# A change to a kernel

A Trainium2 kernel in raw Bass. Each change is traced through the code before it is run; then its result is given, and at the end why.

## The inputs

From the reference program:

~~~python
D_MODEL = 1024
BATCH = 1
SEQ = 256
DEPTH = 2
GRID_W = 64
CTX_LEN = 256
ROPE_BASE = 10000.0
NORM_EPS = 1e-6
LB_FLOOR = 1e-30
Q_BLOCK = 128
CHUNK = 64
GLA_HEADS = 4
GLA_DK = 32
GLA_DV = 64
GLA_GATE_RANK = 16
GLA_GATE_NORM = 16.0
HG_HEADS = 4
HG_DIM = 64
MLA_HEADS = 4
MLA_Q_RANK = 192
MLA_KV_RANK = 128
MLA_NOPE = 64
MLA_ROPE = 32
MLA_DV = 64
DIFF_HEADS = 4
DIFF_DQK = 32
DIFF_DV = 64
PEER_HEADS = 8
PEER_NKEYS = 128
PEER_N_EXPERTS = PEER_NKEYS * PEER_NKEYS
PEER_DQ = 256
PEER_TOPK = 16
TOKEN_BLOCK = 128
GLA_COLS = (GLA_HEADS * GLA_DK, GLA_HEADS * GLA_DK, GLA_HEADS * GLA_DV, GLA_HEADS * GLA_DV, GLA_GATE_RANK, GLA_GATE_RANK)
HG_COLS = (HG_HEADS * HG_DIM,) * 5
MLA_COLS = (MLA_Q_RANK, MLA_KV_RANK, MLA_ROPE)
DIFF_COLS = (DIFF_HEADS * 2 * DIFF_DQK, DIFF_HEADS * 2 * DIFF_DQK, DIFF_HEADS * DIFF_DV)
MIXER_COLS = (sum(GLA_COLS), sum(HG_COLS), sum(MLA_COLS), sum(DIFF_COLS))
IN_COLS = sum(MIXER_COLS)
~~~

The reference program's inputs, by name, type and shape:

~~~text
x: float32 [1, 256, 1024]
c: float32 [1, 1024]
ctx: float32 [1, 256, 1024]
c_ctx: float32 [1024]
ada_w: float32 [2, 1024, 6144]
ada_b: float32 [2, 6144]
norm_mix_g: float32 [2, 1024]
norm_ffn_g: float32 [2, 1024]
w_in: float32 [2, 1024, 3200]
w_out: float32 [2, 1024, 1024]
gla_gate_w: float32 [2, 2, 16, 128]
gla_gate_b: float32 [2, 2, 128]
gla_norm_g: float32 [2, 64]
hgrn_lb_raw: float32 [2, 256]
hgrn_norm_g: float32 [2, 64]
mla_q_norm_g: float32 [2, 192]
mla_kv_norm_g: float32 [2, 128]
mla_w_uq: float32 [2, 192, 384]
mla_w_ukv: float32 [2, 128, 512]
diff_lambda: float32 [2, 4, 32]
diff_norm_g: float32 [2, 64]
peer_wq: float32 [2, 1024, 2048]
peer_keys: float32 [2, 8, 2, 128, 128]
peer_u: float32 [2, 16384, 1024]
peer_v: float32 [2, 16384, 1024]
final_norm_g: float32 [1024]
~~~

## The kernel

This version passes the check below. Parts that the changes do not touch are left out, as marked.

~~~python
from contextlib import ExitStack
import math
import numpy as np
import concourse.bass as bass
from concourse import mybir
F32 = mybir.dt.float32
F32R = mybir.dt.float32r
U32 = mybir.dt.uint32
I32 = mybir.dt.int32
ALU = mybir.AluOpType
ACT = mybir.ActivationFunctionType
AX = mybir.AxisListType.X
P = 128
# ... lines 14 to 16 left out
DC = D_MODEL // P
CTX = 256
SEQ = 256
T = CTX + SEQ
TT = T // P
DEPTH = 2
# ... lines 23 to 25 left out
GLA_GATE_NORM = 16.0
HG_CHUNKS = 2
LB_FLOOR = 1e-30
DV = 64
HEADS = 4
MLA_Q, MLA_KV, MLA_NOPE, MLA_ROPE = 192, 128, 64, 32
MLA_DQ = MLA_NOPE + MLA_ROPE
DIFF_DQK = 32
# ... lines 34 to 36 left out
HZ = 8
CQ0, CQ1, CKV = 12, 13, 14
DQ, DK = 15, 17
FM = 19
SILU_CHUNKS = 6
TMC = 3 * HEADS * DV
KR0, GZ0 = 64, 96
LEVELS = [64, 32, 16, 8, 4, 2, 1]
NL = len(LEVELS)
HALF = P // 2
# ... lines 47 to 51 left out
PH = 8
NKEY = 128
TOPK = 16
# ... lines 55 to 57 left out
SMALL = 2.0 ** -40
UP = 2.0 ** 60
class Chain:
    def __init__(self, sem):
        self.sem, self.n = sem, 0
# ... lines 63 to 68 left out
def f32(ap):
    return ap.bitcast(F32)
def product(nc, out, w, x, start, stop):
    nc.tensor.matmul(out, w[0], x[0], start=start, stop=False)
    nc.tensor.matmul(out, w[0], x[1], start=False, stop=False)
    return nc.tensor.matmul(out, w[1], x[0], start=False, stop=stop)
def bc(ap, axis, n):
    ap = ap.unsqueeze(axis)
    shape = list(ap.shape)
    shape[axis] = n
    return ap.to_broadcast(shape)
# ... lines 80 to 84 left out
def build(nc, d, out):
    ctx = ExitStack()
    layer_sems = []
    def sem(name):
        layer_sems.append(nc.alloc_semaphore(name=name))
        return layer_sems[-1]
# ... lines 91 to 94 left out
    def sb(st, name, shape, dt=F32):
        return st.enter_context(nc.sbuf_tensor(name, shape, dt))
    with ctx:
        ps = ctx.enter_context(nc.psum_tensor("ps", [P, 8, BANK], F32))
        xT = sb(ctx, "xT", [P, DC, T])
        mods = [sb(ctx, f"mod{l}", [P, 6 * DC, 2]) for l in range(DEPTH)]
        ident = sb(ctx, "ident", [P, P])
        ones = sb(ctx, "ones", [P, P])
# ... lines 103 to 111 left out
        cvec = sb(ctx, "cvec", [P, DC, 2])
        silu_c = sb(ctx, "silu_c", [P, DC, 2])
        sel = sb(ctx, "sel", [P, 2])
        onecol = sb(ctx, "onecol", [P, 1])
# ... lines 116 to 127 stand in the diff
                tag = f"ada{l}_{first}"
                self.slab = sb(st, f"{tag}_slab", [P, 2, DC, BANK])
                self.bias = sb(st, f"{tag}_bias", [P, 4 * n])
                self.row = sb(st, f"{tag}_row", [P, 2, BANK])
            def load(self, sp, i):
                c = self.first + i
                if i == 0:
                    sp.dma_start(self.bias[:], d["ada_b"][self.l, :, 4 * c:4 * (c + self.n)]).then_inc(ada_bias_in, 16)
                if i >= 2:
                    sp.wait_ge(ada_row_mm, self.chunks0 + i - 1)
# ... lines 138 to 151 stand in the diff
                        mm = nc.tensor.matmul(ps[32 * q:32 * q + 2, self.banks[i % 2], :], silu_c[:, k, :], self.slab[:, i % 2, k, :],
                                              start=(half == 0), stop=(half == 1))
                mm.then_inc(ada_row_mm, 1)
                if i:
                    self.columns(pe, i - 1)
            def columns(self, pe, i):
                pe.wait_ge(ada_row_ev, self.chunks0 + i + 1)
                for j in range(4):
                    o = 2 * (4 * i + j)
                    mm = nc.tensor.matmul(ps[:, self.banks[2], o:o + 2], self.row[:, i % 2, j * P:(j + 1) * P], sel[:],
                                          start=True, stop=True)
                mm.then_inc(ada_col_mm, 1)
            def evac(self, act, i):
                act.wait_ge(ada_row_mm, self.chunks0 + i + 1)
                if i >= 2:
                    act.wait_ge(ada_col_mm, self.chunks0 + i - 1)
                nc.scalar.activation(self.row[:, i % 2, :], ps[:, self.banks[i % 2], :], ACT.Copy).then_inc(ada_row_ev, 1)
            def add_bias(self, dve):
# ... lines 170 to 176 stand in the diff
            sel_in = sem("sel_in")
            c_done = sem("c_done")
            const = [(xT, d["xT"]), (ident, d["ident"]), (mean64, d["mean64"]), (rotp, d["rotp"]),
                     (cosT, d["cosT"]), (sinT, d["sinT"]), (mask, d["mask"]), (maskd, d["maskd"]), (iota, d["iota"])]
            with ExitStack() as st:
# ... lines 182 to 197 left out
                    def _(pe):
                        pe.wait_ge(c_done, 1)
                        pe.wait_ge(sel_in, 16)
                        for i in range(n):
                            ada.rows(pe, i)
                        ada.columns(pe, n - 1)
                    @block.scalar
                    def _(act):
                        act.wait_ge(c_in, 16)
                        nc.scalar.activation(silu_c[:], cvec[:], ACT.Silu).then_inc(c_done, 1)
                        for i in range(n):
                            ada.evac(act, i)
                    @block.vector
                    def _(dve):
                        ada.clear(dve)
                        nc.vector.memset(ones[:], 1.0)
                        nc.vector.memset(meanD[:], 1.0 / D_MODEL)
                        nc.vector.memset(onecol[:], 1.0)
                        nc.vector.memset(epscol[:], EPS)
                        ada.add_bias(dve)
        def phase_norm(name, gain, mod, which, lo, dst, parts=None, turned=None):
# ... lines 219 to 223 left out
            with ExitStack() as st:
# ... lines 225 to 227 left out
                with nc.Block() as block:
                    @block.sync
                    def _(sp):
                        sp.dma_start(g[:], gain).then_inc(g_in, 16)
# ... lines 232 to 293 left out
                    def _(pool):
                        if which is None:
                            return
                        for k in range(0, DC, 2):
# ... lines 298 to 311 stand in the diff
                wl = sb(st, f"proj_wl{l}", [P, 2, DC, P], F32R)
# ... lines 313 to 341 stand in the diff
                                cols = slice((n % 2) * TMC // 2, (n % 2 + 1) * TMC // 2)
                                t = slice((n // 2) * P, (n // 2 + 1) * P)
                                mm = product(nc, ps[:, n, 0:TMC // 2], (hp[0][:, k, t], hp[1][:, k, t]),
# ... lines 345 to 347 left out
                            if k < DC - 1:
# ... lines 349 to 492 stand in the diff
            xj = range(1 if t0 else 0, 2)
# ... lines 494 to 496 left out
            zeroed, tot_done, pool_arg, pool_q, x_ready = (
                sem(f"scan_{x}{l}") for x in ("zeroed", "tot_done", "pool_arg", "pool_q", "x_ready"))
            heads = [(0, GLA_DK * h, GLA_DK) for h in range(4)] + [(1 + h // 2, 64 * (h % 2), 64) for h in range(4)]
            first = [0, 2, 3, 4]
            RB = 6
            EN = 2 * (NU + 2)
            with ExitStack() as st:
# ... lines 504 to 539 left out
                with nc.Block() as block:
# ... lines 541 to 553 left out
                    def _(dve):
# ... lines 555 to 584 left out
                        def gather(pr):
                            for u, unit in enumerate(UNITS):
                                for m in range(2):
# ... lines 588 to 600 left out
                                    for j, (dr, i) in enumerate(unit):
                                        L = LEVELS[i]
# ... lines 603 to 683 left out
                    def _(pe):
# ... lines 685 to 744 left out
                        def output(pr):
# ... lines 746 to 749 left out
                            for t in range(t0, TT):
# ... lines 751 to 758 left out
                                for j, (s, part, o) in enumerate(parts):
                                    for m in range(2):
                                        h = 2 * pr + m
                                        sco = sc[:, h % 4, t, :] if part is None else joined(h % 4, part)[:, o:o + P]
                                        mm = nc.tensor.matmul(ps[64 * m:64 * m + 64, 6 + pr % 2, t * P:(t + 1) * P],
                                                              tm[:, s, h * DV:(h + 1) * DV], sco,
                                                              start=(j == 0), stop=(j == len(parts) - 1))
                            mm.then_inc(o_mm, 1)
                        for pr in range(4):
                            scores(pr)
# ... lines 769 to 775 stand in the diff
            (loaded, sq_done, sum_done, n_done, qk_mm, qk_ev, rot_mm, rot_ev, prep_done, lam_e, lam_x, s_done, nm_done, exp_done,
             diag_done, t_done, ptc_done, pv_done, oev_done, root_done) = (
                sem(f"attn_{x}{l}") for x in ("loaded", "sq_done", "sum_done", "n_done", "qk_mm", "qk_ev", "rot_mm", "rot_ev",
# ... lines 779 to 784 left out
            with ExitStack() as st:
# ... lines 786 to 802 left out
                mx = sb(st, f"smax{l}", [P, c0[-1]])
# ... lines 804 to 809 stand in the diff
                with nc.Block() as block:
                    @block.sync
                    def _(sp):
                        sp.dma_start(wq[:, 0], d["w_uq"][l, 0:P]).then_inc(loaded, 16)
                        sp.dma_start(wq[0:64, 1], d["w_uq"][l, P:MLA_Q]).then_inc(loaded, 16)
                        sp.dma_start(wkv[:], d["w_ukv"][l]).then_inc(loaded, 16)
                        sp.dma_start(gq[:, 0:1], d["g_q0"][l]).then_inc(loaded, 16)
# ... lines 817 to 822 stand in the diff
                        nc.scalar.activation(sq[0:64, 1, lo:], fm[0:64, CQ1, lo:], ACT.Square)
                        nc.scalar.activation(sq[:, 2], fm[:, CKV, :], ACT.Square).then_inc(sq_done, 1)
                        act.wait_ge(lam_e, 1)
                        nc.scalar.activation(lame[:], lame[:], ACT.Exp).then_inc(lam_x, 1)
                        act.wait_ge(sum_done, 1)
                        for j, (width, a) in enumerate(((MLA_Q, lo), (MLA_KV, 0))):
                            nc.scalar.activation(rs[:, j, a:], ps[:, j, a:], ACT.Sqrt, scale=1.0 / width,
                                                 bias=epscol[:]).then_inc(root_done, 1)
# ... lines 831 to 839 left out
                        def exps(n):
                            for c in range(ncomp[n]):
# ... lines 842 to 846 left out
                                scale = (MLA_DQ if n < HEADS * nt else DIFF_DQK) ** -0.5
                                nc.scalar.activation(pr[:, n % 2, c, 0:ns], ps[:, 2 * (n % 2) + c, 0:ns], ACT.Exp, scale=scale,
                                                     bias=nm[:, j:j + 1], accum_out=rsum[:, j:j + 1]).then_inc(exp_done, 1)
# ... lines 850 to 855 left out
                        def evac(h):
                            act.wait_ge(pv_done, nt * (h + 1))
                            p0 = 64 * (h % 2)
                            nc.scalar.activation(mix[p0:p0 + 64, 4 + h // 2, lo:], ps[p0:p0 + 64, 6 + h % 2, lo:], ACT.Copy).then_inc(oev_done, 1)
                        exps(0)
                        exps(1)
                        for n in range(NUN):
                            turned(n)
                            if n + 2 < NUN:
# ... lines 865 to 870 stand in the diff
                        pe.wait_ge(sq_done, 1)
                        nc.tensor.matmul(ps[:, 0, lo:], ones[:], sq[:, 0, lo:], start=True, stop=False)
                        nc.tensor.matmul(ps[:, 0, lo:], ones[0:64, :], sq[0:64, 1, lo:], start=False, stop=True)
                        nc.tensor.matmul(ps[:, 1, :], ones[:], sq[:, 2], start=True, stop=True).then_inc(sum_done, 1)
# ... lines 875 to 890 left out
                        for n, (rows, x) in enumerate(rots):
                            if n == 5:
                                pe.wait_ge(qk_ev, HEADS)
                            if n >= 2:
                                pe.wait_ge(rot_ev, n - 1)
                            nc.tensor.matmul(ps[rows, 4 + n % 2, 0:SEQ], rotp[rows, rows], x, start=True, stop=True).then_inc(rot_mm, 1)
                        pe.wait_ge(prep_done, 1)
# ... lines 898 to 903 stand in the diff
                                    pe.wait_ge(exp_done, c0[n - 1])
                                if h < HEADS:
# ... lines 906 to 935 left out
                        for n in range(NUN):
                            turn(n)
                            if n + 2 < NUN:
# ... lines 939 to 944 stand in the diff
                        def step(ins):
                            dve_chain(dve, ins)
                        dve.wait_ge(loaded, 7 * 16)
                        step(nc.vector.tensor_tensor(lamp[:], lamr[:, 0:4:2], lamr[:, 1:4:2], ALU.mult))
                        nc.vector.tensor_reduce(lame[:], lamp[:], AX, ALU.add).then_inc(lam_e, 1)
# ... lines 950 to 970 left out
                        def maxima(n):
                            ns = keys_of[n]
                            scale = (MLA_DQ if n < HEADS * nt else DIFF_DQK) ** -0.5
# ... lines 974 to 978 left out
                        def diagonals(n):
                            for c in range(ncomp[n]):
# ... lines 981 to 986 left out
                                    nc.vector.tensor_scalar(dg[:, n % 2, c], ident[:], rinv[:, j:j + 1], None, ALU.mult).then_inc(diag_done, 1)
# ... lines 988 to 997 stand in the diff
                                maxima(n + 2)
        def phase_post(l, lo, fm, mix, ada_part):
            lam_init = 0.8 - 0.6 * math.exp(-0.3 * l)
            chunks = [0, 1, 2, 3, 6, 7]
            loaded, sq_done, sum_done, root_done = (sem(f"post_{x}{l}") for x in ("loaded", "sq_done", "sum_done", "root_done"))
# ... lines 1003 to 1008 left out
                    def _(sp):
                        sp.dma_start(g[:], d["g_head"][l]).then_inc(loaded, 16)
                        if ada:
                            for i in range(ada.n):
                                ada.load(sp, i)
# ... lines 1014 to 1035 left out
                        def step(ins):
                            dve_chain(dve, ins)
# ... lines 1038 to 1051 left out
        def add_gated(l, k, which, src, lo, hi=T):
# ... lines 1053 to 1073 left out
                    def _(sp):
                        for c in range(DC):
                            if c >= RW:
                                sp.wait_ge(lo_done, c - RW + 1)
                            sp.dma_start(slab[:, c % RW], d["w_out"][l, c]).then_inc(w_in[c % RW], 16)
# ... lines 1079 to 1100 left out
                    def _(pool):
                        for c in range(DC):
                            pool.wait_ge(hi_done, c + 1)
                            nc.gpsimd.tensor_tensor(wl[:, c % 2], slab[:, c % RW], f32(wh[:, c % 2]), ALU.subtract).then_inc(lo_done, 1)
                    @block.vector
                    def _(dve):
                        for k in range(DC):
                            dve.wait_ge(xhi_done, k + 1)
                            nc.vector.tensor_tensor(xl[:, k, :], mix[:, k, lo:], f32(xh[:, k, :]), ALU.subtract).then_inc(xlo_done, 1)
                        for c in range(DC):
                            dve.wait_ge(mm_done, c + 1)
                            add_gated(l, c, 2, ps[:, c % 4, :], lo).then_inc(ev_done, 1)
        def phase_route(l, lo, hp, ada_part, sparse, eid, eidT, gate, iT=None, jT=None, gT=None):
# ... lines 1114 to 1234 left out
                    def _(pool):
                        for c in range(HP):
                            pool.wait_ge(hi_done, c + 1)
                            nc.gpsimd.tensor_tensor(wl[:, c % 2], slab[:, c % RW], f32(wh[:, c % 2]), ALU.subtract).then_inc(lo_done, 1)
                    @block.vector
                    def _(dve):
                        def step(ins):
                            dve_chain(dve, ins)
# ... lines 1243 to 1397 left out
        def phase_stream(l, lo, hp, hT):
# ... lines 1399 to 1402 left out
            NS = PH * TOPK
            R = 18
            AHEAD = 32
# ... lines 1406 to 1459 left out
                    def _(sp):
                        for c in range(HP):
                            if c >= RW:
                                sp.wait_ge(lo_done, c - RW + 1)
                            sp.dma_start(slab[:, c % RW], d["w_pq"][l, c]).then_inc(w_in[c % RW], 16)
                            if c == 0:
                                sp.dma_start(kT[:], d["keysT"][l]).then_inc(k_in, 16)
# ... lines 1467 to 1583 left out
                        def evac(t):
                            act.wait_ge(quad_mm, 32 * (t + 1))
                            for half in range(2):
                                nc.scalar.activation(hT[:, t, half * BANK:(half + 1) * BANK], ps[:, 6 + half, :],
                                                     ACT.Copy).then_inc(acc_ev, 1)
# ... lines 1589 to 1596 left out
                        def step(ins):
                            dve_chain(dve, ins)
# ... lines 1599 to 1688 left out
        def phase_mixed(l, hp, hT, eid, eidT, gate):
# ... lines 1690 to 1692 left out
            NS = PH * TOPK
# ... lines 1694 to 1942 left out
        for l in range(DEPTH):
            last_layer = l == DEPTH - 1
            lo = CTX if last_layer else 0
            with ExitStack() as st:
                mix = sb(st, f"mix{l}", [P, DC, T])
                with ExitStack() as st1:
# ... lines 1949 to 1963 stand in the diff
                nt = 2
                own = [sb(st, f"h2_{x}{l}", [P, DC, T - CTX], F32R) for x in ("hi", "lo")]
                hT = sb(st, f"hT{l}", [P, nt, D_MODEL])
                if last_layer:
                    hp = [(CTX, T, *own)]
# ... lines 1969 to 1973 left out
                else:
                    eid, eidT = (sb(st, f"{x}{l}", [P, nt, PH * TOPK], U32) for x in ("eid", "eidT"))
                    gate = sb(st, f"gate{l}", [P, nt, PH * TOPK])
                    with ExitStack() as st1:
                        iT, jT, gT = (sb(st1, f"{x}T{l}", [P, T - CTX]) for x in "ijg")
                        with ExitStack() as st2:
                            hp = [(0, CTX, *(sb(st2, f"h2c_{x}{l}", [P, DC, CTX], F32R) for x in ("hi", "lo"))), (CTX, T, *own)]
# ... lines 1981 to 1994 left out
                def _(sp):
                    sp.dma_start(out, y[:, :, CTX:T]).then_inc(stored, 16)
                    sp.wait_ge(stored, 16)
# ... lines 1998 to 2077 left out
~~~

## The check

Each version is built for the chip and then run in the instruction-level simulator with its race detector on. The run must end, and the outputs must be finite and agree with the reference within bounds. A version can fail by a data race, a semaphore race, a deadlock, NaN or inf, wrong values, a read of memory that it has not written, or a refusal by the build. The simulator fills memory that was never written with NaN and refuses most reads of bytes that still belong to an earlier tile.

## Change 1, to the kernel above

~~~diff
--- before.py
+++ after.py
@@ -116,12 +116,13 @@
         epscol = sb(ctx, "epscol", [P, 1])
         dve_chain = Chain(ctx.enter_context(nc.semaphore("dve_chain")))
         ada_slab_in = [ctx.enter_context(nc.semaphore(f"ada_slab_in{r}")) for r in range(2)]
-        ada_bias_in, ada_zeroed, ada_row_mm, ada_row_ev, ada_col_mm = (
-            ctx.enter_context(nc.semaphore(f"ada_{x}")) for x in ("bias_in", "zeroed", "row_mm", "row_ev", "col_mm"))
+        ada_bias_in, ada_zeroed, ada_row_mm, ada_row_ev, ada_col_mm, ada_added = (
+            ctx.enter_context(nc.semaphore(f"ada_{x}")) for x in ("bias_in", "zeroed", "row_mm", "row_ev", "col_mm", "added"))
         ada_before = [0, 0]
         class AdaPart:
             def __init__(self, st, l, first, n, banks):
                 self.l, self.first, self.n, self.banks = l, first, n, banks
+                self.single = banks[0] == banks[1]
                 self.chunks0, self.part = ada_before
                 ada_before[0] += n
                 ada_before[1] += 1
@@ -138,14 +139,16 @@
                 src = d["ada_w"][self.l, :, c * BANK:(c + 1) * BANK].rearrange("(k p) n -> p k n", p=P)
                 sp.dma_start(self.slab[:, i % 2], src).then_inc(ada_slab_in[i % 2], 16)
             def clear(self, dve):
-                for r in range(2):
-                    nc.vector.memset(ps[:, self.banks[r], :], 0.0).then_inc(ada_zeroed, 1)
+                for r in range(1 if self.single else 2):
+                    zeroed = nc.vector.memset(ps[:, self.banks[r], :], 0.0)
+                zeroed.then_inc(ada_zeroed, 1)
             def rows(self, pe, i):
                 pe.wait_ge(ada_slab_in[i % 2], 16 * ((self.chunks0 + i) // 2 + 1))
-                if i < 2:
-                    pe.wait_ge(ada_zeroed, 2 * self.part + i + 1)
+                ahead = 1 if self.single else 2
+                if i < ahead:
+                    pe.wait_ge(ada_zeroed, self.part + 1)
                 else:
-                    pe.wait_ge(ada_row_ev, self.chunks0 + i - 1)
+                    pe.wait_ge(ada_row_ev, self.chunks0 + i + 1 - ahead)
                 for half in range(2):
                     for q in range(4):
                         k = 4 * half + q
@@ -170,7 +173,8 @@
                 dve.wait_ge(ada_bias_in, 16 * (self.part + 1))
                 dve.wait_ge(ada_col_mm, self.chunks0 + self.n)
                 got = ps[:, self.banks[2], 0:8 * self.n].rearrange("p (n v) -> p n v", v=2)
-                nc.vector.tensor_tensor(mods[self.l][:, 4 * self.first:4 * (self.first + self.n)], got, bc(self.bias[:], 2, 2), ALU.add)
+                nc.vector.tensor_tensor(mods[self.l][:, 4 * self.first:4 * (self.first + self.n)], got, bc(self.bias[:], 2, 2), ALU.add)\
+                    .then_inc(ada_added, 1)
         def phase_start(l, first, n):
             loaded = sem("consts_loaded")
             c_in = sem("c_in")
@@ -298,14 +302,18 @@
                             pool.wait_ge(hi_done, k + 1)
                             for a, b, hi, low in parts:
                                 nc.gpsimd.tensor_tensor(low[:, k, :], dst[:, k, a:b], f32(hi[:, k, :]), ALU.subtract)
-        def phase_proj(l, lo, hp, fm, tm):
-            RW = 4
+        def phase_proj(l, lo, hp, fm, tm, hk, cum, mix):
+            RW = 3
             NT = 2 * TT
+            order = [HZ, HZ + 1, HZ + 2, HZ + 3, CQ1] + [c for c in range(FM) if c not in (HZ, HZ + 1, HZ + 2, HZ + 3, CQ1)]
             w_in = [sem(f"proj_w_in{l}_{r}") for r in range(RW)]
             t_in = [sem(f"projt_w_in{l}_{r}") for r in range(2)]
             hi_done, lo_done, mm_done, ev_done, thi_done, tlo_done, tmm_done, tend = (
                 sem(f"proj_{x}{l}") for x in ("hi", "lo", "mm", "ev", "thi", "tlo", "tmm", "tend"))
+            loaded, z_done, z_read, e_ready, e_done, f_ready, l_done = (
+                sem(f"gates_{x}{l}") for x in ("loaded", "z_done", "z_read", "e_ready", "e_done", "f_ready", "l_done"))
             own = [lo if c in (0, 1, 2, 3, HQ, HQ + 1, GQ, CQ0, DQ, DQ + 1) else 0 for c in range(FM)]
+            Z_AT, GATE_AT = 6, 5
             with ExitStack() as st:
                 slab = sb(st, f"proj_slab{l}", [P, RW, DC, P])
                 wh = sb(st, f"proj_wh{l}", [P, 2, DC, P], F32R)
@@ -313,29 +321,50 @@
                 tslab = sb(st, f"proj_tslab{l}", [P, 2, TMC])
                 th = sb(st, f"proj_th{l}", [P, 2, TMC], F32R)
                 tl = sb(st, f"proj_tl{l}", [P, 2, TMC], F32R)
+                lg = sb(st, f"lg{l}", [P, 6, T])
+                e, r = mix[:, 0:4, :], mix[:, 4:8, :]
+                spare = tm.rearrange("p a n -> p (a n)").rearrange("p (a n) -> p a n", n=T)
+                m, ea = spare[:, 0:4, :], spare[:, 4:6, :]
+                a = sb(st, f"gate_a{l}", [P, 2, T])
+                wg = sb(st, f"gate_w{l}", [P, 2, P])
+                bg = sb(st, f"gate_b{l}", [P, 2])
+                lbr = sb(st, f"lb_raw{l}", [P, DEPTH, HG_CHUNKS])
+                lbe = sb(st, f"lb_exp{l}", [P, DEPTH, HG_CHUNKS])
+                lbs = sb(st, f"lb_sum{l}", [P, 4, HG_CHUNKS])
                 with nc.Block() as block:
                     @block.sync
                     def _(sp):
-                        for c in range(FM):
-                            if c >= RW:
-                                sp.wait_ge(lo_done, c - RW + 1)
-                            sp.dma_start(slab[:, c % RW], d["w_fm"][l, c]).then_inc(w_in[c % RW], 16)
+                        for p, c in enumerate(order):
+                            if p >= RW:
+                                sp.wait_ge(lo_done, p - RW + 1)
+                            sp.dma_start(slab[:, p % RW], d["w_fm"][l, c]).then_inc(w_in[p % RW], 16)
+                            if p == RW - 1:
+                                sp.dma_start(wg[GZ0:P], d["gate_w"][l]).then_inc(loaded, 16)
+                                sp.dma_start(bg[:], d["gate_b"][l]).then_inc(loaded, 16)
+                                sp.dma_start(lbr[:], d["lb_raw"]).then_inc(loaded, 16)
                         for k in range(DC):
                             if k >= 2:
                                 sp.wait_ge(tlo_done, k - 1)
                             sp.dma_start(tslab[:, k % 2], d["w_tm"][l, :, k, :]).then_inc(t_in[k % 2], 16)
                     @block.tensor
                     def _(pe):
-                        for c in range(FM):
-                            pe.wait_ge(lo_done, c + 1)
-                            if c >= 4:
-                                pe.wait_ge(ev_done, c - 3)
-                            a = own[c]
+                        for p, c in enumerate(order):
+                            pe.wait_ge(lo_done, p + 1)
+                            if p >= 4:
+                                pe.wait_ge(ev_done, p - 3)
+                            x = own[c]
                             for k in range(DC):
-                                mm = product(nc, ps[:, c % 4, 0:T - a], (wh[:, c % 2, k, :], wl[:, c % 2, k, :]),
-                                             (hp[0][:, k, a:T], hp[1][:, k, a:T]), k == 0, k == DC - 1)
+                                mm = product(nc, ps[:, p % 4, 0:T - x], (wh[:, p % 2, k, :], wl[:, p % 2, k, :]),
+                                             (hp[0][:, k, x:T], hp[1][:, k, x:T]), k == 0, k == DC - 1)
                             mm.then_inc(mm_done, 1)
+                            if p == Z_AT:
+                                pe.wait_ge(loaded, 48)
+                                pe.wait_ge(ev_done, order.index(CQ1) + 1)
+                                for k in range(2):
+                                    nc.tensor.matmul(ps[:, 4 + k, :], wg[GZ0:P, k, :], fm[GZ0:P, CQ1, :],
+                                                     start=True, stop=True).then_inc(z_done, 1)
                         pe.wait_ge(ev_done, FM)
+                        pe.wait_ge(z_read, 1)
                         for k in range(DC):
                             pe.wait_ge(tlo_done, k + 1)
                             for n in range(NT):
@@ -349,144 +378,125 @@
                                 mm.then_inc(tmm_done, 1)
                     @block.scalar
                     def _(act):
-                        def evac(c):
-                            act.wait_ge(mm_done, c + 1)
-                            a = own[c]
-                            nc.scalar.activation(fm[:, c, a:T], ps[:, c % 4, 0:T - a], ACT.Silu if c < SILU_CHUNKS else ACT.Copy,
+                        def evac(p):
+                            act.wait_ge(mm_done, p + 1)
+                            c = order[p]
+                            x = own[c]
+                            nc.scalar.activation(fm[:, c, x:T], ps[:, p % 4, 0:T - x], ACT.Silu if c < SILU_CHUNKS else ACT.Copy,
                                                  scale=GLA_DK ** -0.5 if c == GQ else 1.0).then_inc(ev_done, 1)
-                        for c in range(FM):
-                            act.wait_ge(w_in[c % RW], 16 * (c // RW + 1))
-                            if c >= 2:
-                                act.wait_ge(mm_done, c - 1)
-                            nc.scalar.activation(wh[:, c % 2], slab[:, c % RW], ACT.Copy).then_inc(hi_done, 1)
-                            if c:
-                                evac(c - 1)
+                        for p in range(FM):
+                            act.wait_ge(w_in[p % RW], 16 * (p // RW + 1))
+                            if p >= 2:
+                                act.wait_ge(mm_done, p - 1)
+                            nc.scalar.activation(wh[:, p % 2], slab[:, p % RW], ACT.Copy).then_inc(hi_done, 1)
+                            if p:
+                                evac(p - 1)
+                            if p == GATE_AT + 2:
+                                act.wait_ge(e_ready, 1)
+                                nc.scalar.activation(lbe[:], lbe[:], ACT.Exp).then_inc(e_done, 1)
+                                act.wait_ge(e_ready, 2)
+                                nc.scalar.activation(e, e, ACT.Exp).then_inc(e_done, 1)
+                            if p == GATE_AT + 4:
+                                act.wait_ge(e_ready, 3)
+                                nc.scalar.activation(ea, ea, ACT.Exp).then_inc(e_done, 1)
+                                act.wait_ge(e_done, 3)
+                                nc.scalar.activation(ea, ea, ACT.Ln, bias=onecol[:], scale=1.0).then_inc(l_done, 1)
                         evac(FM - 1)
                         for k in range(DC):
                             act.wait_ge(t_in[k % 2], 16 * (k // 2 + 1))
                             if k >= 2:
                                 act.wait_ge(tmm_done, k - 1)
                             nc.scalar.activation(th[:, k % 2], tslab[:, k % 2], ACT.Copy).then_inc(thi_done, 1)
+                            if k == 1:
+                                act.wait_ge(f_ready, 1)
+                                nc.scalar.activation(r, r, ACT.Ln).then_inc(l_done, 1)
                     @block.vector
                     def _(dve):
-                        for c in range(FM):
-                            dve.wait_ge(hi_done, c + 1)
-                            nc.vector.tensor_tensor(wl[:, c % 2], slab[:, c % RW], f32(wh[:, c % 2]), ALU.subtract).then_inc(lo_done, 1)
+                        def step(ins):
+                            dve_chain(dve, ins)
+                        def gates():
+                            dve.wait_ge(loaded, 48)
+                            step(nc.vector.tensor_tensor(lbs[:, 0], lbr[:, 0], lbr[:, 1], ALU.max))
+                            nc.vector.tensor_tensor(lbe[:], lbr[:], bc(lbs[:, 0], 1, DEPTH), ALU.subtract).then_inc(e_ready, 1)
+                            dve.wait_ge(ev_done, 4)
+                            nc.vector.tensor_scalar(e, fm[:, HZ:HZ + 4, :], -1.0, 80.0, ALU.mult, ALU.min).then_inc(e_ready, 1)
+                            yield
+                            for k in range(2):
+                                dve.wait_ge(z_done, k + 1)
+                                step(nc.vector.tensor_scalar(a[:, k], ps[:, 4 + k, :], bg[:, k:k + 1], None, ALU.add))
+                            yield
+                            nc.vector.scalar_tensor_tensor(out=ea, in0=a[:], scalar=-1.0, in1=a[:],
+                                                           op0=ALU.mult, op1=ALU.min).then_inc(e_ready, 1)
+                            yield
+                            dve.wait_ge(e_done, 1)
+                            step(nc.vector.tensor_tensor(lbs[:, 0], lbe[:, 0], lbe[:, 1], ALU.add))
+                            step(nc.vector.reciprocal(lbs[:, 1], lbs[:, 0]))
+                            step(nc.vector.tensor_tensor(lbe[:], lbe[:], bc(lbs[:, 1], 1, DEPTH), ALU.mult))
+                            nc.vector.tensor_copy(lbs[:, 0], lbe[:, 0]).then_inc(z_read, 1)
+                            for i in range(1, l + 1):
+                                dve.wait_ge(z_read, 1)
+                                step(nc.vector.tensor_tensor(lbs[:, 0], lbs[:, 0], lbe[:, i], ALU.add))
+                            dve.wait_ge(z_read, 1)
+                            step(nc.vector.tensor_tensor(lbs[:, 1], lbs[:, 0], lbe[:, 0], ALU.subtract))
+                            step(nc.vector.tensor_scalar(lbs[:, 2], lbs[:, 1], -1.0, 1.0, ALU.mult, ALU.add))
+                            step(nc.vector.tensor_scalar(lbs[:, 3], lbs[:, 1], LB_FLOOR, None, ALU.max))
+                            yield
+                            dve.wait_ge(e_done, 2)
+                            step(nc.vector.tensor_scalar(r, e, 1.0, None, ALU.add))
+                            yield
+                            for j in range(4):
+                                step(nc.vector.reciprocal(r[:, j], r[:, j]))
+                                yield
+                            for j in range(4):
+                                c = j % 2
+                                nc.vector.scalar_tensor_tensor(out=hk[:, j], in0=e[:, j], scalar=lbs[:, 2, c:c + 1],
+                                                               in1=r[:, j], op0=ALU.mult, op1=ALU.mult)
+                            yield
+                            for j in range(4):
+                                c = j % 2
+                                step(nc.vector.tensor_scalar(r[:, j], r[:, j], lbs[:, 2, c:c + 1], lbs[:, 3, c:c + 1],
+                                                             ALU.mult, ALU.add))
+                            yield
+                            step(nc.vector.tensor_scalar(m, r, SMALL, None, ALU.is_lt))
+                            step(nc.vector.tensor_scalar(e, m, UP - 1.0, 1.0, ALU.mult, ALU.add))
+                            yield
+                            nc.vector.tensor_tensor(r, r, e, ALU.mult).then_inc(f_ready, 1)
+                            yield
+                            dve.wait_ge(l_done, 1)
+                            step(nc.vector.scalar_tensor_tensor(out=a[:], in0=a[:], scalar=0.0, in1=ea,
+                                                                op0=ALU.min, op1=ALU.subtract))
+                            for k in range(2):
+                                step(nc.vector.tensor_scalar(lg[:, 3 * k], a[:, k], 1.0 / GLA_GATE_NORM, None, ALU.mult))
+                            yield
+                            dve.wait_ge(l_done, 2)
+                            for k in range(2):
+                                step(nc.vector.scalar_tensor_tensor(
+                                    out=lg[:, 3 * k + 1:3 * k + 3], in0=m[:, 2 * k:2 * k + 2], scalar=-60.0 * math.log(2.0),
+                                    in1=r[:, 2 * k:2 * k + 2], op0=ALU.mult, op1=ALU.add))
+                            nc.vector.memset(cum[:, :, :, 0:1], 0.0)
+                            yield
+                            for s in range(6):
+                                for t in range(TT):
+                                    nc.vector.tensor_tensor_scan(cum[:, s, t, 1:P + 1], ones[:], lg[:, s, t * P:(t + 1) * P],
+                                                                 0.0, ALU.mult, ALU.add)
+                                yield
+                        gate = gates()
+                        for p in range(FM):
+                            dve.wait_ge(hi_done, p + 1)
+                            nc.vector.tensor_tensor(wl[:, p % 2], slab[:, p % RW], f32(wh[:, p % 2]), ALU.subtract).then_inc(lo_done, 1)
+                            if p >= GATE_AT:
+                                next(gate)
                         for k in range(DC):
                             dve.wait_ge(thi_done, k + 1)
                             nc.vector.tensor_tensor(tl[:, k % 2], tslab[:, k % 2], f32(th[:, k % 2]), ALU.subtract).then_inc(tlo_done, 1)
+                            if k:
+                                next(gate)
+                        for _ in gate:
+                            pass
                         for n in range(NT):
                             dve.wait_ge(tend, n + 1)
                             cols = slice((n % 2) * TMC // 2, (n % 2 + 1) * TMC // 2)
                             nc.vector.tensor_copy(tm[:, n // 2, cols], ps[:, n, 0:TMC // 2])
-        def phase_gates(l, fm, hk, cum, ada_part):
-            loaded, z_done, e_ready, e_done, f_ready, l_done = (
-                sem(f"gates_{x}{l}") for x in ("loaded", "z_done", "e_ready", "e_done", "f_ready", "l_done"))
-            with ExitStack() as st:
-                lg = sb(st, f"lg{l}", [P, 6, T])
-                e = sb(st, f"gate_e{l}", [P, 4, T])
-                r = sb(st, f"gate_r{l}", [P, 4, T])
-                m = sb(st, f"gate_m{l}", [P, 4, T])
-                a = sb(st, f"gate_a{l}", [P, 2, T])
-                ea = sb(st, f"gate_ea{l}", [P, 2, T])
-                wg = sb(st, f"gate_w{l}", [P, 2, P])
-                bg = sb(st, f"gate_b{l}", [P, 2])
-                lbr = sb(st, f"lb_raw{l}", [P, DEPTH, HG_CHUNKS])
-                lbe = sb(st, f"lb_exp{l}", [P, DEPTH, HG_CHUNKS])
-                lbs = sb(st, f"lb_sum{l}", [P, 4, HG_CHUNKS])
-                ada = AdaPart(st, *ada_part, (2, 3, 4)) if ada_part else None
-                with nc.Block() as block:
-                    @block.sync
-                    def _(sp):
-                        sp.dma_start(wg[GZ0:P], d["gate_w"][l]).then_inc(loaded, 16)
-                        sp.dma_start(bg[:], d["gate_b"][l]).then_inc(loaded, 16)
-                        sp.dma_start(lbr[:], d["lb_raw"]).then_inc(loaded, 16)
-                        if ada:
-                            for i in range(ada.n):
-                                ada.load(sp, i)
-                    @block.tensor
-                    def _(pe):
-                        pe.wait_ge(loaded, 48)
-                        for k in range(2):
-                            nc.tensor.matmul(ps[:, k, :], wg[GZ0:P, k, :], fm[GZ0:P, CQ1, :],
-                                             start=True, stop=True).then_inc(z_done, 1)
-                        if ada:
-                            for i in range(ada.n):
-                                ada.rows(pe, i)
-                            ada.columns(pe, ada.n - 1)
-                    @block.scalar
-                    def _(act):
-                        act.wait_ge(e_ready, 1)
-                        nc.scalar.activation(lbe[:], lbe[:], ACT.Exp).then_inc(e_done, 1)
-                        act.wait_ge(e_ready, 2)
-                        nc.scalar.activation(e[:], e[:], ACT.Exp).then_inc(e_done, 1)
-                        act.wait_ge(e_ready, 3)
-                        nc.scalar.activation(ea[:], ea[:], ACT.Exp).then_inc(e_done, 1)
-                        act.wait_ge(e_done, 3)
-                        nc.scalar.activation(ea[:], ea[:], ACT.Ln, bias=onecol[:], scale=1.0).then_inc(l_done, 1)
-                        if ada:
-                            ada.evac(act, 0)
-                        act.wait_ge(f_ready, 1)
-                        nc.scalar.activation(r[:], r[:], ACT.Ln).then_inc(l_done, 1)
-                        if ada:
-                            for i in range(1, ada.n):
-                                ada.evac(act, i)
-                    @block.vector
-                    def _(dve):
-                        def step(ins):
-                            dve_chain(dve, ins)
-                        if ada:
-                            ada.clear(dve)
-                        dve.wait_ge(loaded, 48)
-                        step(nc.vector.tensor_tensor(lbs[:, 0], lbr[:, 0], lbr[:, 1], ALU.max))
-                        nc.vector.tensor_tensor(lbe[:], lbr[:], bc(lbs[:, 0], 1, DEPTH), ALU.subtract).then_inc(e_ready, 1)
-                        nc.vector.tensor_scalar(e[:], fm[:, HZ:HZ + 4, :], -1.0, 80.0, ALU.mult, ALU.min).then_inc(e_ready, 1)
-                        for k in range(2):
-                            dve.wait_ge(z_done, k + 1)
-                            step(nc.vector.tensor_scalar(a[:, k], ps[:, k, :], bg[:, k:k + 1], None, ALU.add))
-                        nc.vector.scalar_tensor_tensor(out=ea[:], in0=a[:], scalar=-1.0, in1=a[:],
-                                                       op0=ALU.mult, op1=ALU.min).then_inc(e_ready, 1)
-                        dve.wait_ge(e_done, 1)
-                        step(nc.vector.tensor_tensor(lbs[:, 0], lbe[:, 0], lbe[:, 1], ALU.add))
-                        step(nc.vector.reciprocal(lbs[:, 1], lbs[:, 0]))
-                        step(nc.vector.tensor_tensor(lbe[:], lbe[:], bc(lbs[:, 1], 1, DEPTH), ALU.mult))
-                        step(nc.vector.tensor_copy(lbs[:, 0], lbe[:, 0]))
-                        for i in range(1, l + 1):
-                            step(nc.vector.tensor_tensor(lbs[:, 0], lbs[:, 0], lbe[:, i], ALU.add))
-                        step(nc.vector.tensor_tensor(lbs[:, 1], lbs[:, 0], lbe[:, 0], ALU.subtract))
-                        step(nc.vector.tensor_scalar(lbs[:, 2], lbs[:, 1], -1.0, 1.0, ALU.mult, ALU.add))
-                        step(nc.vector.tensor_scalar(lbs[:, 3], lbs[:, 1], LB_FLOOR, None, ALU.max))
-                        dve.wait_ge(e_done, 2)
-                        step(nc.vector.tensor_scalar(r[:], e[:], 1.0, None, ALU.add))
-                        step(nc.vector.reciprocal(r[:], r[:]))
-                        for j in range(4):
-                            c = j % 2
-                            nc.vector.scalar_tensor_tensor(out=hk[:, j], in0=e[:, j], scalar=lbs[:, 2, c:c + 1],
-                                                           in1=r[:, j], op0=ALU.mult, op1=ALU.mult)
-                        for j in range(4):
-                            c = j % 2
-                            step(nc.vector.tensor_scalar(r[:, j], r[:, j], lbs[:, 2, c:c + 1], lbs[:, 3, c:c + 1],
-                                                         ALU.mult, ALU.add))
-                        step(nc.vector.tensor_scalar(m[:], r[:], SMALL, None, ALU.is_lt))
-                        step(nc.vector.tensor_scalar(e[:], m[:], UP - 1.0, 1.0, ALU.mult, ALU.add))
-                        nc.vector.tensor_tensor(r[:], r[:], e[:], ALU.mult).then_inc(f_ready, 1)
-                        dve.wait_ge(l_done, 1)
-                        step(nc.vector.scalar_tensor_tensor(out=a[:], in0=a[:], scalar=0.0, in1=ea[:],
-                                                            op0=ALU.min, op1=ALU.subtract))
-                        for k in range(2):
-                            step(nc.vector.tensor_scalar(lg[:, 3 * k], a[:, k], 1.0 / GLA_GATE_NORM, None, ALU.mult))
-                        dve.wait_ge(l_done, 2)
-                        for k in range(2):
-                            step(nc.vector.scalar_tensor_tensor(
-                                out=lg[:, 3 * k + 1:3 * k + 3], in0=m[:, 2 * k:2 * k + 2], scalar=-60.0 * math.log(2.0),
-                                in1=r[:, 2 * k:2 * k + 2], op0=ALU.mult, op1=ALU.add))
-                        nc.vector.memset(cum[:, :, :, 0:1], 0.0)
-                        for s in range(6):
-                            for t in range(TT):
-                                nc.vector.tensor_tensor_scan(cum[:, s, t, 1:P + 1], ones[:], lg[:, s, t * P:(t + 1) * P],
-                                                             0.0, ALU.mult, ALU.add)
-                        if ada:
-                            ada.add_bias(dve)
         def phase_scan(l, lo, fm, tm, hk, cum, mix):
             t0 = lo // P
             nt = TT - t0
@@ -769,7 +779,7 @@
                             if pr:
                                 output(pr - 1)
                         output(3)
-        def phase_attn(l, lo, fm, tm, mix):
+        def phase_attn(l, lo, fm, tm, mix, ada_part):
             t0 = lo // P
             nt = TT - t0
             lam_init = 0.8 - 0.6 * math.exp(-0.3 * l)
@@ -804,6 +814,8 @@
                 nm = sb(st, f"nsmax{l}", [P, c0[-1]])
                 rsum = sb(st, f"rsum{l}", [P, c0[-1]])
                 rinv = sb(st, f"rinv{l}", [P, c0[-1]])
+                ada = AdaPart(st, *ada_part, (1, 1, 3)) if ada_part else None
+                ada_units = {1 + 3 * i: i for i in range(ada.n)} if ada else {}
                 rots = [(slice(0, P), fm[:, DQ + j, CTX:T]) for j in range(4)] + \
                        [(slice(KR0, KR0 + 32), fm[KR0:KR0 + 32, CQ1, CTX:T])] + \
                        [(slice(KR0, KR0 + 32), qh[KR0:KR0 + 32, h, CTX:T]) for h in range(HEADS)]
@@ -817,6 +829,9 @@
                         sp.dma_start(gq[0:64, 1:2], d["g_q1"][l]).then_inc(loaded, 16)
                         sp.dma_start(gkv[:], d["g_kv"][l]).then_inc(loaded, 16)
                         sp.dma_start(lamr[:], d["lam"][l].partition_broadcast(P)).then_inc(loaded, 16)
+                        if ada:
+                            for i in range(ada.n):
+                                ada.load(sp, i)
                     @block.scalar
                     def _(act):
                         nc.scalar.activation(sq[:, 0, lo:], fm[:, CQ0, lo:], ACT.Square)
@@ -865,6 +880,8 @@
                                 exps(n + 2)
                             if n % nt == 1 and n > nt:
                                 evac(n // nt - 1)
+                            if n in ada_units:
+                                ada.evac(act, ada_units[n])
                         evac(2 * HEADS - 1)
                     @block.tensor
                     def _(pe):
@@ -898,6 +915,8 @@
                         pe.wait_ge(qk_ev, 3 * HEADS)
                         def scores(n):
                             h, t = n // nt, t0 + n % nt
+                            if ada and n == HEADS * nt:
+                                pe.wait_ge(ada_added, ada.part + 1)
                             ns = T if t >= 2 else CTX
                             for c in range(ncomp[n]):
                                 if n >= 2:
@@ -939,6 +958,10 @@
                                 scores(n + 2)
                             if n:
                                 values(n - 1)
+                            if n in ada_units:
+                                ada.rows(pe, ada_units[n])
+                            if ada and n == 3 * ada.n:
+                                ada.columns(pe, ada.n - 1)
                         values(NUN - 1)
                     @block.vector
                     def _(dve):
@@ -988,10 +1011,15 @@
                                 else:
                                     nc.vector.tensor_scalar(dg[:, n % 2, c], ident[:], rinv[:, j:j + 1], nlam[:], ALU.mult, ALU.mult)\
                                         .then_inc(diag_done, 1)
+                        if ada:
+                            dve.wait_ge(qk_ev, 3 * HEADS)
+                            ada.clear(dve)
                         maxima(0)
                         maxima(1)
                         diagonals(0)
                         for n in range(NUN):
+                            if ada and n == 3 * ada.n + 1:
+                                ada.add_bias(dve)
                             if n + 1 < NUN:
                                 diagonals(n + 1)
                             if n + 2 < NUN:
@@ -1949,15 +1977,14 @@
                     fm = sb(st1, f"fm{l}", [P, FM, T])
                     tm = sb(st1, f"tm{l}", [P, TT, TMC])
                     with ExitStack() as st2:
-                        hp = [sb(st2, f"h_{x}{l}", [P, DC, T], F32R) for x in ("hi", "lo")]
-                        phase_norm(f"norm_mix{l}", d["norm_mix_g"][l], mods[l], 0, 0, mix, [(0, T, *hp)])
-                        phase_proj(l, lo, hp, fm, tm)
-                    with ExitStack() as st2:
                         hk = sb(st2, f"hk{l}", [P, 4, T])
                         cum = sb(st2, f"cum{l}", [P, 6, TT, P + 1])
-                        phase_gates(l, fm, hk, cum, (0, 4, 4) if l == 0 else None)
+                        with ExitStack() as st3:
+                            hp = [sb(st3, f"h_{x}{l}", [P, DC, T], F32R) for x in ("hi", "lo")]
+                            phase_norm(f"norm_mix{l}", d["norm_mix_g"][l], mods[l], 0, 0, mix, [(0, T, *hp)])
+                            phase_proj(l, lo, hp, fm, tm, hk, cum, mix)
                         phase_scan(l, lo, fm, tm, hk, cum, mix)
-                    phase_attn(l, lo, fm, tm, mix)
+                    phase_attn(l, lo, fm, tm, mix, (0, 4, 4) if l == 0 else None)
                     phase_post(l, lo, fm, mix, (0, 8, 4) if l == 0 else None)
                 phase_out(l, lo, mix)
             with ExitStack() as st:
~~~

### Trace

1. The hunks, in order.
 - AdaPart gains the semaphore `ada_added` and the flag `single`.
 - `clear` memsets one bank if single and increments `ada_zeroed` once per part. `rows` uses `ahead`. `add_bias` increments `ada_added`.
 - `phase_proj`: RW 4 to 3, chunk order HZ..HZ+3, CQ1, rest. The gate work moves in, with `e`, `r` in `mix`, `m`, `ea` in `tm`, gate logits in banks 4 and 5, new `gates_*` semaphores and a generator on Vector.
 - `phase_gates` is removed.
 - `phase_attn` takes the ada part (0,4,4) with banks (1,1,3).
 - The driver allocates `hk` and `cum` outside `hp`.

2. AdaPart counts. Does one `ada_zeroed` per part cover two memsets? The increment is on the last memset. The Trainium skill (VectorE) says the next op does not start until the pipe empties, so the last completing means both have. `rows` waits `self.part + 1`; parts are built in phase order, one increment each. For two banks `chunks0 + i + 1 - 2` equals the old `chunks0 + i - 1`. For one bank, row i waits `chunks0 + i`, which is evac of i-1. Closed.

3. Generator trips. Segments ending in a yield: lower-bound/e 1, z 2, ea 3, lbs 4, r=e+1 5, four reciprocals 6-9, hk 10, affine 11, m/e 12, f_ready 13, lg gate 14, lg HG and memset 15, six scans 16-21. `next` runs for p=5..18 (14 times) and k=1..7 (7 times): 21. No StopIteration, and the final `for _ in gate` finds nothing left but the return.

4. Can the interleaving deadlock?
 - Segment 1 at p=5 waits `loaded` 48 (DMAs issued at p==2, before any wait on the queue) and `ev_done` 4. evac(3) runs at ACT p=4 and needs lo_done 4; six were given.
 - Segment 2 at p=6 waits `z_done`. PE at p=6 needs lo_done 7 (given before `next`) and `ev_done` 5, which is evac(4) at ACT p=5.
 - ACT p=7 waits e_ready 1 and 2, both from segment 1. It gave hi_done 8 first.
 - Segment 3 at p=7 gives e_ready 3; ACT waits for that at p=9.
 - Segment 4 waits e_done 1 and segment 5 waits e_done 2, both made at the end of ACT p=7.
 - Segment 14 at p=18 waits l_done 1, made at ACT p=9.
 - Segment 15 at k=1 waits l_done 2. ACT makes it at k==1, after thi_done 2 and after f_ready from p=17. No cycle.

5. Reads of `fm` under the new order. Positions 0..3 are HZ..HZ+3 and position 4 is CQ1; `own` is 0 for all five. `ev_done` 4 covers `fm[:, HZ:HZ+4, :]`; `order.index(CQ1) + 1` is 5. ScalarE is strict FIFO per the skill, so these counts name the intended evacuations. Closed.

6. The slab ring of three. The DMA for p waits lo_done p-2, which is the subtraction of chunk p-3, the slot's last user; ACT's read came before through hi_done. `w_in[p % 3]` reaches 16*(p//3+1) with one DMA in flight per slot. For p=18: slot 0, 112, seventh load. Closed.

7. Banks 4 and 5. Projection uses `p % 4`, so 0 to 3. The second projection writes `ps[:, n, ...]` for n up to 7 and overwrites 4 and 5. The PE waits `z_read` 1, which comes from the `lbs` copy in segment 4. Both reads of banks 4 and 5 were `step`-chained before that. Closed.

8. Vector read-after-write. `lbs[:, 0]` copied without `step` is followed by `wait_ge(z_read, 1)` before its use, in the loop for l=1 and directly for l=0. `a` is stepped before `ea`; `r`, `m`, `e` are stepped before their next readers. `hk` is not read here; the scan phase reads it after the block.

9. Aliases. `mix` is the norm's destination in an earlier block, consumed there by the hi/low split, and proj reads `hp`. `e` and `r` are disjoint halves. `tm` is 4*768 = 3072 = 6*512 words, so `m` takes four rows and `ea` two. Does the final `tensor_copy(tm...)` overwrite live values? The `ea` read and both `m` reads are stepped, in segments 14 and 15, before the copies. ACT's Exp and Ln on `ea` ended before l_done 1. All of `tm` is rewritten. Closed.

10. Space in proj, bytes per partition. xT 16384, mods 768, ident and ones 1024, small columns 144: 18320. mix, fm, tm: 16384+38912+12288 gives 85904. hk 8192 and cum 12384: 106480. hp 32768: 139248. slab 12288, wh and wl 16384: 167920. Token slabs 18432: 186352. lg 12288, a 4096, wg 1024, small 72: 203832. The skill gives about 208 KiB, leaving about 9,000 for the left-out constants (meanD, mean64, rotp, cosT, sinT, mask, maskd, iota). The squares take 1536, and SEQ-wide tables would take 2048. The shapes of mask, maskd and iota are left out, so the total cannot be formed; tight but not shown over.

11. Ada in attention, l=0: nt=4, MLA units 0..15, one component, score banks `2*(n%2)` = 0 and 2. Banks 1 and 3 are free until unit 16 by the printed `exps`. The early bank 1 holds the KV sum of squares and perhaps q/k/v products; Vector waits `qk_ev` 12 before `clear`, and PE waits the same before scores. The middle lines are left out, but the PE and Vector gates match.

12. Ada timing. `ada_units` is {1:0, 4:1, 7:2, 10:3}. PE runs rows(0) at n=1 after `zeroed`, ACT evac(0) at n=1, rows(1) then columns(0) at n=4, and so on; columns(3) at n=12 waits row_ev from ACT n=10. Vector calls `add_bias` at n=13. `scores(16)` is issued at PE n=14 and waits `ada_added`. Does Vector need anything from PE n=14 before n=13's `add_bias`? It has finished maxima(14), whose scores ran at PE n=12, so no.

13. Order into unit 16 and after. `ada_added` follows col_mm, which follows row_ev 4, so the last read of bank 1 and the read of bank 3 are both done before banks 0 to 3 carry difference scores. Columns use full-row operands; rows of chunk i+1 wait for evac i. evac(2) waits `ada_col_mm` chunks0+1, from columns(0) at n=4, so `row` is safe. `load` is on the sync queue after the weight DMAs, and waits row_mm for i>=2. For l=1 `ada` is None and every use is guarded.

14. Semaphores. z_done, z_read, e_ready, e_done, f_ready and l_done each have one incrementing engine; loaded is waited at its full 48. New operands are fp32 in SBUF, or Vector reading one PSUM input, which is legal.

15. Weighing. No race, cycle or stale read was found. The riskiest new access is the reuse of bank 3 by ada beside the scores, closed by `pe.wait_ge(ada_added, ada.part + 1)`. What remains open is the SBUF total, with about 9,000 bytes for left-out constants. The forecast is a pass.

Verdict before the run: it passes the check (chance of passing: 82 in 100).

### Result

The version passed the check.

## Why change 1 passed

A near version failed with a data race:

~~~text
PsumBankConflict: PSUM bank conflict (core 0): DVE READ(ps) and the earlier PE WRITE(ps) both use PSUM bank 3, partitions 0-31, and nothing orders them: the earlier instruction is PE instruction #1530 and engine DVE is only synchronized with PE instructions through #1524.
Prior Instruction I-3361 :  PE Matmult wait:S[attn_exp_done0]>=16 out=[dt.float32@ps_set+1536:[[4096, 128], [1, 256]]] in=[dt.float32@fm0_set+320000:[[9728, 32], [1, 256]], dt.float32@fm0_set+319104:[[9728, 32], [1, 128]]] start_tensor_calc=True stop_tensor_calc=True tile_size=(32, 128) tile_position=(32, 0)  update:S[attn_s_done0]++1
[cut]
~~~

From that version to this one:

~~~diff
--- before.py
+++ after.py
@@ -117,6 +117,6 @@
         dve_chain = Chain(ctx.enter_context(nc.semaphore("dve_chain")))
         ada_slab_in = [ctx.enter_context(nc.semaphore(f"ada_slab_in{r}")) for r in range(2)]
-        ada_bias_in, ada_zeroed, ada_row_mm, ada_row_ev, ada_col_mm = (
-            ctx.enter_context(nc.semaphore(f"ada_{x}")) for x in ("bias_in", "zeroed", "row_mm", "row_ev", "col_mm"))
+        ada_bias_in, ada_zeroed, ada_row_mm, ada_row_ev, ada_col_mm, ada_added = (
+            ctx.enter_context(nc.semaphore(f"ada_{x}")) for x in ("bias_in", "zeroed", "row_mm", "row_ev", "col_mm", "added"))
         ada_before = [0, 0]
         class AdaPart:
@@ -174,5 +174,6 @@
                 dve.wait_ge(ada_col_mm, self.chunks0 + self.n)
                 got = ps[:, self.banks[2], 0:8 * self.n].rearrange("p (n v) -> p n v", v=2)
-                nc.vector.tensor_tensor(mods[self.l][:, 4 * self.first:4 * (self.first + self.n)], got, bc(self.bias[:], 2, 2), ALU.add)
+                nc.vector.tensor_tensor(mods[self.l][:, 4 * self.first:4 * (self.first + self.n)], got, bc(self.bias[:], 2, 2), ALU.add)\
+                    .then_inc(ada_added, 1)
         def phase_start(l, first, n):
             loaded = sem("consts_loaded")
@@ -815,5 +816,5 @@
                 rinv = sb(st, f"rinv{l}", [P, c0[-1]])
                 ada = AdaPart(st, *ada_part, (1, 1, 3)) if ada_part else None
-                ada_units = {2 + 3 * i: i for i in range(ada.n)} if ada else {}
+                ada_units = {1 + 3 * i: i for i in range(ada.n)} if ada else {}
                 rots = [(slice(0, P), fm[:, DQ + j, CTX:T]) for j in range(4)] + \
                        [(slice(KR0, KR0 + 32), fm[KR0:KR0 + 32, CQ1, CTX:T])] + \
@@ -915,4 +916,6 @@
                         def scores(n):
                             h, t = n // nt, t0 + n % nt
+                            if ada and n == HEADS * nt:
+                                pe.wait_ge(ada_added, ada.part + 1)
                             ns = T if t >= 2 else CTX
                             for c in range(ncomp[n]):
@@ -958,5 +961,5 @@
                             if n in ada_units:
                                 ada.rows(pe, ada_units[n])
-                            if ada and n == 2 + 3 * ada.n:
+                            if ada and n == 3 * ada.n:
                                 ada.columns(pe, ada.n - 1)
                         values(NUN - 1)
@@ -1016,5 +1019,5 @@
                         diagonals(0)
                         for n in range(NUN):
-                            if ada and n == 2 + 3 * ada.n + 1:
+                            if ada and n == 3 * ada.n + 1:
                                 ada.add_bias(dve)
                             if n + 1 < NUN:
~~~

The tightest place is PSUM bank 3 in `phase_attn`: `self.columns` fills it, `add_bias` reads it on Vector, and from n=17 `scores` writes it, since `2 * (n % 2) + c` is 3. Here `columns(pe, ada.n - 1)` runs at n=12 and `add_bias` at n=13. Before `scores(16)`, the PE runs `pe.wait_ge(ada_added, ada.part + 1)`, which only the bias add's `.then_inc(ada_added, 1)` can meet, so every later write of banks 0 to 3 follows that read.

The near version ran `columns` at n=14 and `add_bias` at n=15, with no wait. On the PE, `scores(17)` comes at n=15, just after those columns. Its wait is the printed `S[attn_exp_done0]>=16`, its output `ps_set+1536` starts bank 3, and nothing tied it to the bias add. The message prints no DVE instruction; that it is `add_bias` is likely, because it waits only on the columns and the bias load.

The deciding rule is in the message and the Trainium skill's PSUM page: two engines on one bank and 32-partition quadrant must be ordered. Beyond a collision, the scores could also overwrite the columns before the add. Moving the add alone, without the wait, is not run.

On a chip. No chip run of this version is shown, and a pass in the simulator leaves that open.

The trace in hindsight. Steps 12 and 13 decided it: `add_bias` at 13, `scores(16)` at PE n=14 behind `ada_added`, banks 1 and 3 both covered.

Step 2 is false in "the next op does not start until the pipe empties": the skill page adds that an op which is not held starts earlier, and that the drain is no visibility fence. For banks (1,1,3) there is a single memset, so it does not matter there. Step 9's "both `m` reads are stepped, in segments 14 and 15" undercounts: three instructions read `m`, one in segment 12 and two in 15, all stepped.

Step 10's constants and step 11's early bank 1 use rested on left-out lines; the build settles the space, and the simulator raised nothing on bank 1.

To carry over. When a side job borrows PSUM banks that later loop trips will claim, find the first trip that writes each borrowed bank and the wait, on the writing engine, that the borrower's last read must satisfy.
